# A change to a kernel

A Trainium2 kernel in Tile. Each change is traced through the code before it is run; then its result is given, and at the end why.

## The inputs

From the reference program:

~~~python
D_MODEL = 1024
BATCH = 1
SEQ = 128
DEPTH = 2
DEC_BATCH = 1
DEC_SEQ = 512
PAST_LEN = 256
GRID_W = 64
HEAD_DIM = 64
N_Q_HEADS = 8
N_KV_HEADS = 2
GQA_GROUP = N_Q_HEADS // N_KV_HEADS
ATTN_W = N_Q_HEADS * HEAD_DIM
KV_W = N_KV_HEADS * HEAD_DIM
ROPE_AXIS_PAIRS = HEAD_DIM // 4
ROPE_THETA = 10000.0
Q_BLOCK = 128
SSM_W = D_MODEL // 2
SSM_GROUP = 16
N_SSM_GROUPS = SSM_W // SSM_GROUP
STATE_P = 64
DT_MIN = 1e-3
DT_MAX = 1e-1
FOURIER_W = D_MODEL // 2
FOURIER_GROUPS = 4
FOURIER_GW = FOURIER_W // FOURIER_GROUPS
N_BRANCH = 3
D_IN = ATTN_W + 2 * KV_W + SSM_W + FOURIER_W + N_BRANCH * D_MODEL
SPLITS = [ATTN_W, ATTN_W + KV_W, ATTN_W + 2 * KV_W, ATTN_W + 2 * KV_W + SSM_W,
          ATTN_W + 2 * KV_W + SSM_W + FOURIER_W]
D_FF = ((8 * D_MODEL // 3 + 127) // 128) * 128
CONV_W = 3
EPS = 1e-6
ALPHA = (2 * DEPTH) ** 0.25
BETA = (8 * DEPTH) ** -0.25
kernel_name = "hybrid_diffusion_prefix_trunk_step"
~~~

The reference program's inputs, by name, type and shape:

~~~text
x_prompt: float32 [1, 128, 1024]
x_sample: float32 [1, 512, 1024]
c: float32 [1, 1024]
cache_k: float32 [1, 2, 256, 2, 64]
cache_v: float32 [1, 2, 256, 2, 64]
state_ssm: float32 [1, 2, 2, 32, 64, 2]
c_ctx: float32 [1024]
w_ada: float32 [2, 1024, 6144]
b_ada: float32 [2, 6144]
w_in: float32 [2, 1024, 4864]
q_norm_g: float32 [2, 64]
k_norm_g: float32 [2, 64]
ssm_a_re: float32 [2, 2, 32, 64]
ssm_a_im: float32 [2, 2, 32, 64]
ssm_log_dt: float32 [2, 2, 32]
ssm_b_re: float32 [2, 2, 32, 64, 16]
ssm_b_im: float32 [2, 2, 32, 64, 16]
ssm_c_re: float32 [2, 2, 32, 16, 64]
ssm_c_im: float32 [2, 2, 32, 16, 64]
ssm_d: float32 [2, 512]
w_glu: float32 [2, 512, 512]
b_glu: float32 [2, 512]
w_br_attn: float32 [2, 512, 1024]
w_br_ssm: float32 [2, 512, 1024]
w_br_four: float32 [2, 512, 1024]
w_out: float32 [2, 1024, 1024]
ln1_g: float32 [2, 1024]
ln1_b: float32 [2, 1024]
w_up: float32 [2, 1024, 5632]
conv_w: float32 [2, 3, 5632]
conv_b: float32 [2, 5632]
w_down: float32 [2, 2816, 1024]
ln2_g: float32 [2, 1024]
ln2_b: float32 [2, 1024]
~~~

## The kernel

This version passes the check below. Parts that the changes do not touch are left out, as marked.

~~~python
import math
from contextlib import ExitStack
import numpy as np
import concourse.bass as bass
import concourse.tile as tile
from concourse import mybir
from concourse._compat import with_exitstack
F32 = mybir.dt.float32
F32R = mybir.dt.float32r
I32 = mybir.dt.int32
AF = mybir.ActivationFunctionType
OP = mybir.AluOpType
AX = mybir.AxisListType
PSUM = bass.MemoryType.PSUM
DRAM = bass.MemoryType.DRAM
P = 128
NL = 2
D = 1024
KT = 8
NTOK = 640
HW = (256, 384)
HS = (slice(0, 256), slice(256, 640))
HB = (0, 256, 640)
NPR = 128
NFF = 22
ALPHA = (2 * NL) ** 0.25
EPS = 1e-6
SEG = {0: [(0, 128, 0), (128, 256, 1)], 1: [(0, 384, 1)]}
NCH = 80
VP = 65
class Trunk:
    def __init__(self, ctx, tc, ins, outs):
        self.ctx, self.tc, self.nc = ctx, tc, tc.nc
        self.i, self.o = ins, outs
        tp = tc.tile_pool
        self.const = ctx.enter_context(tp(name="const", bufs=1))
        self.wp = ctx.enter_context(tp(name="wp", bufs=1))
        self.main = ctx.enter_context(tp(name="main", bufs=1))
        self.small = ctx.enter_context(tp(name="small", bufs=1))
# ... lines 40 to 54 stand in the diff
        self.mmx = n
        def off():
            self.mmx = 0
        st.callback(off)
        return st
    def ld(self, dst, src):
        return self.nc.sync.dma_start(dst, src)
    def split(self, h, l, src):
        nc = self.nc
        nc.scalar.copy(h, src)
        nc.vector.tensor_tensor(l, src, h.bitcast(F32), OP.subtract)
    def wunit(self, src, n=1024):
        raw = self.wp.tile([P, 1024], F32, name="wraw", tag="wraw", bufs=3)
        self.ld(raw[:, :n], src)
        h = self.wp.tile([P, 1024], F32R, name="wh", tag="wh", bufs=4)
        l = self.wp.tile([P, 1024], F32R, name="wl", tag="wl", bufs=4)
        self.split(h[:, :n], l[:, :n], raw[:, :n])
        return h, l
    def mm3(self, ps, pairs):
        mm = self.nc.tensor.matmul
        n = len(pairs)
        for j, (wh, wl, xh, xl) in enumerate(pairs):
# ... lines 77 to 79 left out
    def stream(self, tiles, operand, consume, lag):
        loaded = {}
        n = len(tiles)
        def go(j, half):
            key, src, width, offs = tiles[j]
            if src not in loaded:
                loaded[src] = self.wunit(self.usrc(src), width)
            h, l = loaded[src]
            pairs = []
# ... lines 89 to 100 stand in the diff
        name, idx = src
        ap = self.i[name]
# ... lines 103 to 109 stand in the diff
        nc.vector.tensor_scalar(out.bitcast(I32), a.bitcast(I32), -1.0, float(0x5F3759DF), op0=OP.mult, op1=OP.add)
        nc.vector.tensor_scalar(a, v, -0.5, None, op0=OP.mult)
        for _ in range(iters):
            nc.vector.tensor_tensor(b, out, out, OP.mult)
            nc.vector.tensor_tensor(b, b, a, OP.mult)
            nc.vector.scalar_tensor_tensor(out, b, 1.5, out, OP.add, OP.mult)
    def constants(self):
        nc, c = self.nc, self.const
        self.ident = c.tile([P, P], F32, name="ident")
        self.ld(self.ident, self.i["ident"])
        self.ones = c.tile([P, P], F32, name="ones")
        nc.vector.memset(self.ones, 1.0 / D)
        self.x0 = None
    def silu_c(self):
        nc, s = self.nc, self.small
        cv = s.tile([P, KT, 2], F32, name="cv")
        self.ld(cv, self.i["cvec"])
        t = s.tile([P, KT, 2], F32, name="cvt")
        nc.scalar.activation(t, cv, AF.Tanh, scale=0.5)
# ... lines 129 to 133 left out
        for l in range(NL):
            self.mod.append(s.tile([P, 6, KT, 2], F32, name=f"mod{l}"))
            b = s.tile([P, 6, KT], F32, name=f"bada{l}")
            self.ld(b, self.i["b_ada"][l])
            self.bada.append(b)
        self.adar = s.tile([P, 256], F32, name="adar")
# ... lines 140 to 155 stand in the diff
        src = pt[:, :256].rearrange("p (h j q) -> p h j q", h=2, j=4)
# ... lines 157 to 162 stand in the diff
        return t
    def derive_u(self, l):
        nc, s, m = self.nc, self.small, self.mod[l]
        sc = s.tile([P, KT, 2], F32, name=f"su{l}")
# ... lines 167 to 189 left out
    def modsplit(self, src, half, sc, sh, dt, uh, ul):
        nc = self.nc
        t = self.main.tile([P, 384], F32, name="ut", tag="ut", bufs=2)[:, :HW[half]]
        for a, b, v in SEG[half]:
            nc.scalar.activation(uh[:, dt, a:b], src[:, a:b], AF.Identity, bias=sh[:, dt, v:v + 1], scale=sc[:, dt, v:v + 1])
            nc.vector.tensor_scalar(t[:, a:b], src[:, a:b], sc[:, dt, v:v + 1], sh[:, dt, v:v + 1], op0=OP.mult, op1=OP.add)
        nc.vector.tensor_tensor(ul[:, dt], t, uh[:, dt].bitcast(F32), OP.subtract)
    def utiles(self):
        t = {}
        for half in range(2):
# ... lines 200 to 243 stand in the diff
        s = self.small
        p = self.prep
# ... lines 246 to 248 left out
        with tc.tile_pool(name="zoh", bufs=1, side="right") as z:
# ... lines 250 to 351 left out
    def ssm_prep(self, l):
# ... lines 353 to 357 left out
        gl = slice(l * 32, (l + 1) * 32)
        with tc.tile_pool(name=f"prep{l}", bufs=1, side="right") as z, tc.tile_pool(name=f"prps{l}", bufs=1, space=PSUM, side="right") as zp:
            raw = {}
            for n in ("b_re", "b_im", "c_re", "c_im"):
                raw[n] = z.tile([P, 32, 16], F32, name=n)
                self.ld(raw[n], self.i[n][l])
            br, bi, cr, ci = (raw[n] for n in ("b_re", "b_im", "c_re", "c_im"))
# ... lines 365 to 376 left out
            t1 = z.tile([P, 32, 16], F32, name="pt1")
            f = [self.fzero[:, ri, gl].unsqueeze(2).broadcast_to((P, 32, 16)) for ri in range(2)]
            for ri, (x, y, op) in enumerate(((br, bi, OP.subtract), (bi, br, OP.add))):
                V.tensor_tensor(t1, f[0], x, OP.mult)
                V.tensor_tensor(bb[:, ri, :32], f[1], y, OP.mult)
                V.tensor_tensor(bb[:, ri, :32], t1, bb[:, ri, :32], op)
            for d in range(2):
                r = slice(64 * d, 64 * d + 64)
# ... lines 385 to 391 stand in the diff
                def lb(tab):
                    return tab[:, gg].unsqueeze(3).broadcast_to(shp)
                def nb(x):
                    return x[:, gs].unsqueeze(2).broadcast_to(shp)
                def prod(tab, out, ri, a, b, op):
                    ta = z.tile([P, 4, 8, 16], F32, name="pa", tag="pa", bufs=2)
# ... lines 398 to 407 left out
                for hh in range(2):
                    pt = zp.tile([P, 512], F32, name="ptp", tag="ptp", bufs=2)
# ... lines 410 to 438 left out
        for ch in range(8):
# ... lines 440 to 452 left out
        gl = slice(l * 32, (l + 1) * 32)
# ... lines 454 to 466 left out
    def ssm_out(self, l, z, zp, V, U, yd):
        nc = self.nc
        fw, bw = slice(0, 64), slice(64, 128)
        for hf in range(2):
            Y = z.tile([P, 16, NCH], F32, name="Yh", tag="Yh", bufs=1)
            for c4 in range(4):
# ... lines 473 to 485 left out
                for t in range(8):
                    src = pd[g0:g0 + 4, :, (7 - t) * 16:(7 - t) * 16 + P].rearrange("g n q -> n g q")
# ... lines 488 to 504 left out
    def layer(self, l):
        nc, tc = self.nc, self.tc
        st = ExitStack()
        u = self.u
        i = self.i
        sd = self.dram.tile([512, 8, NCH], F32, name=f"sd{l}")
        yd = self.dram.tile([512, 8, NCH], F32, name=f"yd{l}")
        td = self.dram.tile([24, P, NTOK], F32, name=f"td{l}")
        def uop(half, kt, key):
            return u[half, "h"][:, kt], u[half, "l"][:, kt]
# ... lines 515 to 520 stand in the diff
        sre = {}
        def take_s(ct, half, ps):
            if half == 0:
                sre[ct] = z.tile([P, 8, NCH], F32, name="sre", tag="sre", bufs=2)
            nc.scalar.copy(sre[ct][:, :, HB[half] // 8:HB[half + 1] // 8], ps.rearrange("p (c t) -> p t c", t=8))
            if half == 1:
                self.ld(sd[ct * P:(ct + 1) * P], sre[ct])
        self.stream([wz(j) for j in range(4)], uop, take_s, 1)
        U = z.tile([P, 32, NCH], F32, name="U")
        for t in range(8):
            self.ld(U[t * 16:(t + 1) * 16], sd[:, t, :].rearrange("(g n) c -> n g c", n=16))
        X = self.main.tile([P, 5248], F32, name="Vst", tag="X", bufs=1)
        V = X.rearrange("p (s q) -> p s q", q=64)
# ... lines 534 to 566 stand in the diff
            src = yb[:, ct, :, HB[half] // 8:HB[half + 1] // 8].rearrange("p t c -> p c t")
            t3 = t.rearrange("p (c t) -> p c t", t=8)
            nc.vector.scalar_tensor_tensor(t3, t3, 1.0, src, OP.add, OP.mult)
            nc.scalar.activation(sh[half][:, ct], t, AF.Copy, scale=0.25)
            nc.vector.scalar_tensor_tensor(sl[half][:, ct], t, 0.25, sh[half][:, ct].bitcast(F32), OP.mult, OP.subtract)
# ... lines 572 to 583 stand in the diff
                if first:
                    nc.vector.scalar_tensor_tensor(acc, t, 1.0, ps, OP.add, OP.mult)
# ... lines 586 to 588 left out
                if last:
                    self.split(mh[half, "h"][:, dt], mh[half, "l"][:, dt], acc)
            self.stream([(dt, ("w_br", (l, bi, dt // 2)), 1024, [(dt % 2) * 512 + kt * P for kt in range(4)]) for dt in range(8)],
                        operand, take, 1)
# ... lines 593 to 606 stand in the diff
        self.ln[l] = self.lnp(l)
        g1, g2, a2, c2 = self.derive(l)
        r = self.main.tile([P, 5248], F32, name="rt", tag="X", bufs=1)
        rh = [r[:, KT * HB[h]:KT * HB[h + 1]].rearrange("p (k t) -> p k t", k=KT) for h in range(2)]
# ... lines 611 to 617 stand in the diff
                x = rh[half][:, dt, a:b]
                nc.vector.scalar_tensor_tensor(x, ps[:, a:b], g[:, dt, v:v + 1], x, OP.mult, OP.add)
        def take_out(dt, half, ps):
            resid(dt, half, ps, g1)
            self.ln_add(lst, half, rh[half], dt)
            if dt == KT - 1:
                if not u2:
                    u2.update(self.utiles())
                self.ln_finish(lst[half], rh[half], half, a2, c2, self.ln[l][:, 0], self.ln[l][:, 1], u2)
        self.stream([(dt, ("w_out", (l, dt)), 1024, [kt * P for kt in range(8)]) for dt in range(8)],
                    lambda half, kt, key: (mh[half, "h"][:, kt], mh[half, "l"][:, kt]), take_out, 2)
# ... lines 629 to 637 stand in the diff
            nc.gpsimd.tensor_scalar(r[:, dt], r[:, dt], g[:, dt:dt + 1], b[:, dt:dt + 1], op0=OP.mult, op1=OP.add)
        if out is not None:
            self.ld(out[:, :, HS[half]], r)
    def fourier(self, l, uop, wz, fh, fl):
        nc, tc = self.nc, self.tc
        with tc.tile_pool(name=f"fou{l}", bufs=1, side="right") as z, tc.tile_pool(name=f"foup{l}", bufs=1, space=PSUM, side="right") as zp:
            fT = z.tile([P, 4, NTOK], F32, name="fT")
            def take_f(j, half, ps):
                nc.scalar.copy(fT[:, j - 4, HS[half]], ps)
            self.stream([wz(4 + j) for j in range(4)], uop, take_f, 1)
            cd = z.tile([P, 256], F32, name="cd")
            self.ld(cd, self.i["dft_c"])
            lp = z.tile([P, 2, P], F32, name="lp")
            self.ld(lp, self.i["dft_p"])
            ls = z.tile([P, 4, 2, 258], F32, name="ls")
            self.ld(ls, self.i["dft_s"])
            for g in range(4):
                ab = z.tile([P, 5, 256], F32, name="ab", tag="ab", bufs=2)
                for tt in range(5):
                    ps = zp.tile([P, 512], F32, name="psa", tag="psa", bufs=3)
                    nc.tensor.matmul(ps[:, :256], fT[:, g, tt * P:(tt + 1) * P], cd, start=True, stop=True)
                    nc.scalar.copy(ab[:, tt], ps[:, :256])
                f = z.tile([P, NTOK], F32, name="fo", tag="fo", bufs=2)
                ps = zp.tile([P, 512], F32, name="psp", tag="psa", bufs=3)
                for q in range(2):
                    nc.tensor.matmul(ps[:, :P], ab[:, 0, q * P:(q + 1) * P], lp[:, q], start=q == 0, stop=q == 1)
                nc.scalar.copy(f[:, :P], ps[:, :P])
                pq = []
                for q in range(2):
                    ps = zp.tile([P, 512], F32, name="psq", tag="psa", bufs=3)
                    for kt in range(4):
                        nc.tensor.matmul(ps[:, :258], ab[:, 1 + kt, q * P:(q + 1) * P], ls[:, kt, q], start=kt == 0, stop=kt == 3)
                    pq.append(ps)
                qs = z.tile([P, 258], F32, name="qs", tag="qs", bufs=2)
                nc.scalar.copy(qs, pq[1][:, :258])
                nc.vector.tensor_tensor(f[:, P:P + 257], pq[0][:, :257], qs[:, :257], OP.add)
# ... lines 674 to 680 stand in the diff
        def lhs(tt, n, kt):
# ... lines 682 to 804 stand in the diff
        nb = 1 if nk == 1 else 2
        S = zp.tile([P, 2, 512], F32, name="S", tag="S", bufs=2)
        for b in range(nb):
            k0 = 0 if nk == 1 else P + b * 384
            for hl in range(2):
                nc.tensor.matmul(S[:, b, :w], q, kt[:, hl, k0:k0 + w], start=hl == 0, stop=hl == 1)
        sv = S[:, :nb, :w]
        st = z.tile([P, 4], F32, name="st", tag="st", bufs=4)
        nc.vector.tensor_reduce(st[:, 0:1], sv, AX.XY, OP.max)
        nc.vector.tensor_scalar(st[:, 1:2], st[:, 0:1], -0.125, None, op0=OP.mult)
        p = z.tile([P, 768], F32, name="prob", tag="prob", bufs=2)
        pv = p[:, :nb * w].rearrange("p (b w) -> p b w", b=nb)
        nc.scalar.activation(pv, sv, AF.Exp, bias=st[:, 1:2], scale=0.125, accum_out=st[:, 2:3])
        nc.vector.reciprocal(st[:, 3:4], st[:, 2:3])
# ... lines 819 to 825 stand in the diff
    def ffn(self, l, u2, rh, resid, g2):
        nc, tc = self.nc, self.tc
# ... lines 828 to 837 stand in the diff
                pst, act = {}, {}
                def take_up(j, half, ps):
# ... lines 840 to 842 left out
                    A, B = pst.pop((j, 0)), pst.pop((j, 1))
# ... lines 844 to 896 left out
        return ap
    def run(self, layers=NL):
# ... lines 899 to 926 stand in the diff
@with_exitstack
def trunk_kernel(ctx, tc, ins, outs, layers=NL):
    Trunk(ctx, tc, ins, outs).run(layers)
OUTS = {
    "y": (P, KT, NTOK),
    "k": (NL, P, P),
# ... lines 933 to 935 left out
def _layout(a):
    f = np.float32
    A = {k: np.asarray(v) for k, v in a.items()}
# ... lines 939 to 945 left out
    def units(w, n):
# ... lines 947 to 961 left out
    t1 = np.repeat(c, 2, axis=1)
    t2 = np.stack([-s, s], -1).reshape(n, 64)
    r["rope"] = np.stack([t1, t2], 0).reshape(2, 4, P, 64).transpose(2, 0, 1, 3).astype(f)
    for nm, src in (("ck", "cache_k"), ("cv", "cache_v")):
# ... lines 966 to 971 left out
    for nm in ("b_re", "b_im"):
        r[nm] = A["ssm_" + nm].transpose(0, 1, 3, 2, 4).reshape(NL, P, 32, 16)
    for nm in ("c_re", "c_im"):
# ... lines 975 to 991 left out
    cv = np.concatenate([A["conv_w"], A["conv_b"][:, None]], 1).reshape(NL, 4, 2, NFF, P)
# ... lines 993 to 1003 left out
def _collect(res):
    y = res["y"].transpose(1, 0, 2).reshape(D, NTOK).T
    yp = np.ascontiguousarray(y[:NPR])[None]
# ... lines 1007 to 1011 left out
def kernel(**inputs):
    import concourse.bacc as _bacc
    import concourse.tile as _tile
# ... lines 1015 to 1017 left out
    for name, a in _layout(inputs).items():
        arrays[f"in_{name}_dram"] = a
# ... lines 1020 to 1026 stand in the diff
~~~

## The check

Each version is built for the chip and then run in the instruction-level simulator with its race detector on. The run must end, and the outputs must be finite and agree with the reference within bounds. A version can fail by a data race, a semaphore race, a deadlock, NaN or inf, wrong values, a read of memory that it has not written, or a refusal by the build. The simulator fills memory that was never written with NaN and refuses most reads of bytes that still belong to an earlier tile. Tile gives a tile its slot at its first write; tiles of one tag take their slots in the order in which the code first writes them, while other ready work may be reordered; a deadlock over slots is found when the kernel is built. The race detector takes semaphore waits and drains, with what follows from them, as order. Queue order serves between TensorE's matmuls and transposes, except in the row-tile case below; on another engine it does not order a compute instruction's write after an earlier compute instruction's read, whatever the distance. It also counts as data races, when nothing orders them, two engines on one PSUM bank and 32-partition quadrant, reads included; two matmuls from different row tiles of one tiling mode into one bank and quadrant; and two Pool instructions in which different Q7 cores both read or both write the same 16 partitions, the cores being counted from each operand's start partition. A wait on an engine's compute instruction covers its earlier compute instructions. Most reads of SBUF or PSUM bytes last written under another tensor's name are refused, padding included.

## Change 1, to the kernel above

~~~diff
--- before.py
+++ after.py
@@ -40,15 +40,12 @@
         self.ps = ctx.enter_context(tp(name="ps", bufs=1, space=PSUM))
         self.dram = ctx.enter_context(tp(name="scr", bufs=1, space=DRAM))
         self.engs = [self.nc.vector, self.nc.gpsimd]
-    def psum(self, tag, shape=(P, 512), pool=None, bufs=None):
-        b = {"sd": 1}.get(tag, bufs)
-        return (pool or self.ps).tile(list(shape), F32, name="ps_" + tag, tag=tag, bufs=b)
-    def mmbank(self):
+    def mmbank(self, nm):
         k = self.mmi % (2 + self.mmx)
         self.mmi += 1
         if k < 2:
-            return self.ps.tile([P, 512], F32, name="ps_mm", tag="mm", bufs=2)
-        return self.mmpool.tile([P, 512], F32, name="ps_mx", tag="mx", bufs=self.mmx)
+            return self.ps.tile([P, 512], F32, name="mm_" + nm, tag="mm", bufs=2)
+        return self.mmpool.tile([P, 512], F32, name="mm_" + nm, tag="mx", bufs=self.mmx)
     def mmextra(self, n):
         st = ExitStack()
         self.mmpool = st.enter_context(self.tc.tile_pool(name=f"mmx{self.mmi}", bufs=1, space=PSUM))
@@ -89,12 +86,13 @@
             for kt, o in enumerate(offs):
                 xh, xl = operand(half, kt, key)
                 pairs.append((h[:, o:o + P], l[:, o:o + P], xh, xl))
-            ps = self.mmbank()
+            ps = self.mmbank(src[0])
             self.mm3(ps[:, :HW[half]], pairs)
             consume(key, half, ps[:, :HW[half]])
         for j in range(n + lag):
             if j < n:
                 go(j, 0)
+            self.fill()
             if j >= lag:
                 go(j - lag, 1)
     def usrc(self, src):
@@ -103,7 +101,7 @@
         for k in idx:
             ap = ap[k]
         return ap
-    def rsqrt(self, out, v, tmp, shape_n, iters=3):
+    def rsqrt(self, out, v, tmp, iters=3):
         nc = self.nc
         a, b = tmp
         nc.vector.tensor_scalar(a.bitcast(I32), v.bitcast(I32), 1, None, op0=OP.logical_shift_right)
@@ -140,16 +138,17 @@
         nc.vector.memset(self.adar, 0.0)
     def ada(self, l, vec):
         nc = self.nc
-        ps = self.psum("sd")
+        ps = self.adp.tile([P, 512], F32, name="adps", tag="ad", bufs=1)
         for kt in range(KT):
             raw = self.wp.tile([P, 1024], F32, name="araw", tag="wraw", bufs=3)
             self.ld(raw, self.i["w_ada"][l][vec][kt])
             for j in range(4):
                 nc.tensor.matmul(ps[32 * j:32 * j + 2, :256], self.cs[:, kt, :], raw[:, 256 * j:256 * (j + 1)],
                                  start=kt == 0, stop=kt == KT - 1, tile_position=(0, 32 * j))
+            yield
         for j in range(4):
             nc.scalar.copy(self.adar[32 * j:32 * j + 2, :], ps[32 * j:32 * j + 2, :256])
-        pt = self.psum("sd")
+        pt = self.adp.tile([P, 512], F32, name="adpt", tag="ad", bufs=1)
         for h in range(2):
             nc.tensor.transpose(pt[:, h * P:(h + 1) * P], self.adar[:, h * P:(h + 1) * P], self.ident)
         m = self.mod[l][:, vec]
@@ -157,6 +156,19 @@
         for v in range(2):
             nc.vector.tensor_tensor(m[:, :, v].rearrange("p (j h) -> p h j", h=2), src[:, :, :, v],
                                     self.bada[l][:, vec].rearrange("p (j h) -> p h j", h=2), OP.add)
+        yield
+    def fill(self, n=1):
+        while n and self.fillers:
+            if next(self.fillers[0], "end") == "end":
+                self.fillers.pop(0)
+            else:
+                n -= 1
+    def adpool(self, names):
+        st = ExitStack()
+        self.adp = st.enter_context(self.tc.tile_pool(name=f"adp{self.mmi}", bufs=1, space=PSUM))
+        self.fillers = [self.ada(l, v) for l, v in names]
+        st.callback(lambda: self.fill(1 << 30))
+        return st
     def lnp(self, l):
         t = self.small.tile([P, 4, KT], F32, name=f"lnp{l}")
         self.ld(t, self.i["lnp"][l])
@@ -200,44 +212,53 @@
             for n in ("h", "l"):
                 t[half, n] = self.main.tile([P, KT, HW[half]], F32R, name=f"u{n}{half}", tag=f"U{half}", bufs=2)
         return t
-    def ln_begin(self):
-        return {}
+    def shift(self, r):
+        nc = self.nc
+        n = r.shape[2]
+        s = self.main.tile([P, 384], F32, name="shs", tag="lns", bufs=4)[:, :n]
+        nc.gpsimd.tensor_tensor(s, r[:, 0], r[:, 1], OP.add)
+        for dt in range(2, KT):
+            nc.gpsimd.tensor_tensor(s, s, r[:, dt], OP.add)
+        ps = self.mmbank("shift")
+        nc.tensor.matmul(ps[:, :n], self.ones, s, start=True, stop=True)
+        for dt in range(KT):
+            nc.vector.tensor_tensor(r[:, dt], r[:, dt], ps[:, :n], OP.subtract)
     def ln_add(self, st, half, r, dt):
         nc = self.nc
-        if dt == 1:
-            s = st[half] = self.main.tile([P, 384], F32, name="lns", tag="lns", bufs=2)[:, :HW[half]]
-            nc.vector.tensor_tensor(s, r[:, 0], r[:, 1], OP.add)
-        elif dt > 1:
-            s = st[half]
-            nc.vector.tensor_tensor(s, s, r[:, dt], OP.add)
-    def ln_half(self, st, r):
+        n = HW[half]
+        sq = self.main.tile([P, 384], F32, name="lnsq", tag="lnsq", bufs=2)[:, :n]
+        eng = nc.gpsimd if dt < 6 else nc.vector
+        if dt == 0:
+            st[half] = [self.main.tile([P, 384], F32, name=f"ln{x}", tag="lns", bufs=4)[:, :n] for x in "sq"]
+            s, q = st[half]
+            nc.scalar.activation(q, r[:, 0], AF.Square)
+            return
+        s, q = st[half]
+        nc.scalar.activation(sq, r[:, dt], AF.Square)
+        eng.tensor_tensor(s, r[:, 0] if dt == 1 else s, r[:, dt], OP.add)
+        eng.tensor_tensor(q, q, sq, OP.add)
+    def ln_half(self, st, n):
         nc, m = self.nc, self.main
-        nt = r.shape[2] // P
-        n = nt * P
-        ps = self.psum("sd")
-        nc.tensor.matmul(ps[:, :n], self.ones, st, start=True, stop=True)
-        q = m.tile([P, 384], F32, name="lnq", tag="lns", bufs=2)[:, :n]
-        for dt in range(KT):
-            nc.vector.tensor_tensor(r[:, dt], r[:, dt], ps[:, :n], OP.subtract)
-            sq = m.tile([P, 384], F32, name="lnsq", tag="lnsq", bufs=2)[:, :n]
-            nc.scalar.activation(sq, r[:, dt], AF.Square)
-            if dt == 0:
-                q0 = sq
-            elif dt == 1:
-                nc.vector.tensor_tensor(q, q0, sq, OP.add)
-            else:
-                nc.vector.tensor_tensor(q, q, sq, OP.add)
-        pv = self.psum("sd")
-        for j in range(nt):
-            nc.tensor.matmul(pv[:, j:j + 1], q[:, j * P:(j + 1) * P], self.ones[:, 0:1], start=True, stop=True)
-        w = m.tile([P, 4, 4], F32, name="lnw", tag="lnw", bufs=2)
-        v, rs, t1, t2 = (w[:, k, :nt] for k in range(4))
-        nc.vector.tensor_scalar(v, pv[:, :nt], EPS / ALPHA ** 2, None, op0=OP.add)
-        self.rsqrt(rs, v, (t1, t2), 3)
-        pr = self.psum("sd")
-        for j in range(nt):
-            nc.tensor.matmul(pr[:, j * P:(j + 1) * P], w[:, 1, j:j + 1].broadcast_to((P, P)), self.ident, start=True, stop=True)
-        return pr
+        s, q = st
+        nt = n // P
+        pv = self.mmbank("lnv")
+        for k, x in enumerate((s, q)):
+            for j in range(nt):
+                nc.tensor.matmul(pv[:, 4 * k + j:4 * k + j + 1], x[:, j * P:(j + 1) * P], self.ones[:, 0:1], start=True, stop=True)
+        w = m.tile([P, 6, 4], F32, name="lnw", tag="lnw", bufs=2)
+        mu, v, rs, t1, t2, nm = (w[:, k, :nt] for k in range(6))
+        nc.vector.tensor_copy(mu, pv[:, :nt])
+        nc.vector.tensor_tensor(t1, mu, mu, OP.mult)
+        nc.vector.scalar_tensor_tensor(v, pv[:, 4:4 + nt], EPS / ALPHA ** 2, t1, OP.add, OP.subtract)
+        self.rsqrt(rs, v, (t1, t2))
+        nc.vector.tensor_tensor(nm, mu, rs, OP.mult)
+        out = []
+        for x in (2, 5):
+            pr = self.mmbank("lnb")
+            for j in range(nt):
+                nc.tensor.matmul(pr[:, j * P:(j + 1) * P], w[:, x, j:j + 1].broadcast_to((P, P)), self.ident, start=True, stop=True)
+            out.append(pr[:, :n])
+        return out
     def ssm_scalars(self):
         nc, tc = self.nc, self.tc
         G = NL * 32
@@ -385,7 +406,7 @@
                 V.tensor_copy(bz[r, d], bb[r])
             for ch in range(8):
                 g0 = ch * 4
-                eng = self.engs[ch % 2]
+                eng = self.engs[int(ch % 4 == 3)]
                 gs = slice(g0, g0 + 4)
                 gg = slice(l * 32 + g0, l * 32 + g0 + 4)
                 shp = (P, 4, 8, 16)
@@ -515,6 +536,7 @@
         def wz(j):
             return (j, ("wz", (l, j)), 1024, [kt * P for kt in range(8)])
         mx = self.mmextra(2)
+        ad = self.adpool([(0, v) for v in (2, 3, 4, 5)] if l == 0 else [])
         s1 = ExitStack()
         z = s1.enter_context(tc.tile_pool(name=f"ssm{l}", bufs=1, side="right"))
         zp = s1.enter_context(tc.tile_pool(name=f"ssmp{l}", bufs=1, space=PSUM, side="right"))
@@ -534,33 +556,33 @@
         self.ssm_scan(l, z, zp, V, U)
         self.ssm_out(l, z, zp, V, U, yd)
         s1.close()
+        gt = {}
+        def take_gate(j, half, ps):
+            if half == 0:
+                gt[j] = self.main.tile([P, NTOK], F32, name="gt", tag="gt", bufs=3)
+            nc.scalar.activation(gt[j][:, HS[half]], ps, AF.Tanh, scale=0.5)
+            if half == 1:
+                self.ld(td[j - 8], gt[j])
+        self.stream([wz(16 + j) for j in range(16)], uop, take_gate, 1)
         br = st.enter_context(tc.tile_pool(name=f"br{l}", bufs=1, side="right"))
+        def brtiles(nm):
+            return [br.tile([P, 4, HW[h]], F32R, name=f"{nm}{h}", tag=f"BR{h}", bufs=3) for h in range(2)]
         s1 = ExitStack()
         z = s1.enter_context(tc.tile_pool(name=f"glu{l}", bufs=1, side="right"))
         yb = z.tile([P, 4, 8, NCH], F32, name="yb")
         for ct in range(4):
             self.ld(yb[:, ct], yd[ct * P:(ct + 1) * P])
-        gh = [br.tile([P, 4, HW[h]], F32R, name=f"gh{h}", tag=f"BR{h}", bufs=3) for h in range(2)]
-        glo = [br.tile([P, 4, HW[h]], F32R, name=f"gl{h}", tag=f"BR{h}", bufs=3) for h in range(2)]
+        gh, glo = ([z.tile([P, 4, HW[h]], F32R, name=f"{n}{h}") for h in range(2)] for n in ("gh", "gl"))
         for half in range(2):
             for ct in range(4):
                 src = yb[:, ct, :, HB[half] // 8:HB[half + 1] // 8].rearrange("p t c -> p c t")
                 h = gh[half][:, ct].rearrange("p (c t) -> p c t", t=8)
                 nc.scalar.copy(h, src)
                 nc.vector.tensor_tensor(glo[half][:, ct].rearrange("p (c t) -> p c t", t=8), src, h.bitcast(F32), OP.subtract)
-        gt = {}
-        def take_gate(j, half, ps):
-            if half == 0:
-                gt[j] = self.main.tile([P, NTOK], F32, name="gt", tag="gt", bufs=2)
-            nc.scalar.activation(gt[j][:, HS[half]], ps, AF.Tanh, scale=0.5)
-            if half == 1:
-                self.ld(td[j - 8], gt[j])
-        self.stream([wz(8 + j) for j in range(24)], uop, take_gate, 1)
         bg = self.small.tile([P, 4], F32, name=f"bg{l}")
         self.ld(bg, i["b_glu"][l])
         nc.vector.tensor_scalar(bg, bg, 0.5, None, op0=OP.mult)
-        sh = [br.tile([P, 4, HW[h]], F32R, name=f"sh{h}", tag=f"BR{h}", bufs=3) for h in range(2)]
-        sl = [br.tile([P, 4, HW[h]], F32R, name=f"sl{h}", tag=f"BR{h}", bufs=3) for h in range(2)]
+        sh, sl = brtiles("sh"), brtiles("sl")
         def take_glu(ct, half, ps):
             t = z.tile([P, 384], F32, name="glut", tag="glut", bufs=2)[:, :HW[half]]
             nc.scalar.activation(t, ps, AF.Tanh, scale=0.25, bias=bg[:, ct:ct + 1])
@@ -572,12 +594,19 @@
         self.stream([(ct, ("w_glu", (l, ct // 2)), 1024, [(ct % 2) * 512 + kt * P for kt in range(4)]) for ct in range(4)],
                     lambda half, kt, key: (gh[half][:, kt], glo[half][:, kt]), take_glu, 1)
         s1.close()
+        fh, fl = brtiles("fh"), brtiles("fl")
+        self.fourier(l, uop, wz, fh, fl)
+        z = st.enter_context(tc.tile_pool(name=f"att{l}", bufs=1, side="right"))
+        QT, KTt, vt = self.qkv(l, z)
+        self.stream([wz(8 + j) for j in range(8)], uop, take_gate, 1)
+        ad.close()
+        mx.close()
         m = {}
         def branch(bi, first, last, operand, mh=None):
             tl = {}
             def take(dt, half, ps):
                 if half == 0:
-                    tl[dt] = self.main.tile([P, NTOK], F32, name="tl", tag="tl", bufs=2)
+                    tl[dt] = self.main.tile([P, NTOK], F32, name="tl", tag="gt", bufs=3)
                     self.ld(tl[dt], td[bi * 8 + dt])
                 t = tl[dt][:, HS[half]]
                 acc = m["t"][:, dt, HS[half]]
@@ -593,14 +622,9 @@
         xm = self.main.tile([P, 5248], F32, name="mt", tag="X", bufs=1)
         m["t"] = xm[:, :5120].rearrange("p (k t) -> p k t", t=NTOK)
         branch(1, True, False, lambda half, kt, key: (sh[half][:, kt], sl[half][:, kt]))
-        fh = [br.tile([P, 4, HW[h]], F32R, name=f"fh{h}", tag=f"BR{h}", bufs=3) for h in range(2)]
-        fl = [br.tile([P, 4, HW[h]], F32R, name=f"fl{h}", tag=f"BR{h}", bufs=3) for h in range(2)]
-        self.fourier(l, uop, wz, fh, fl)
-        mx.close()
         branch(2, False, False, lambda half, kt, key: (fh[half][:, kt], fl[half][:, kt]))
-        ah = [br.tile([P, 4, HW[h]], F32R, name=f"ah{h}", tag=f"BR{h}", bufs=3) for h in range(2)]
-        al = [br.tile([P, 4, HW[h]], F32R, name=f"al{h}", tag=f"BR{h}", bufs=3) for h in range(2)]
-        self.attention(l, ah, al)
+        ah, al = brtiles("ah"), brtiles("al")
+        self.attention(l, QT, KTt, vt, ah, al)
         mh = self.utiles()
         branch(0, False, True, lambda half, kt, key: (ah[half][:, kt], al[half][:, kt]), mh)
         st.close()
@@ -611,7 +635,9 @@
         xsrc = self.i["xt"] if l == 0 else self.xd
         for half in range(2):
             self.ld(rh[half], xsrc[:, :, HS[half]])
-        lst = self.ln_begin()
+        for half in range(2):
+            self.shift(rh[half])
+        lst = {}
         u2 = {}
         def resid(dt, half, ps, g):
             for a, b, v in SEG[half]:
@@ -629,9 +655,10 @@
         self.ffn(l, u2, rh, resid, g2)
     def ln_finish(self, s, r, half, a, c, g, b, u, out=None):
         nc = self.nc
-        pr = self.ln_half(s, r)
+        pr, pn = self.ln_half(s, HW[half])
         for dt in range(KT):
-            nc.vector.tensor_tensor(r[:, dt], r[:, dt], pr[:, :HW[half]], OP.mult)
+            nc.vector.tensor_tensor(r[:, dt], r[:, dt], pr, OP.mult)
+            nc.vector.tensor_tensor(r[:, dt], r[:, dt], pn, OP.subtract)
             if u is not None:
                 self.modsplit(r[:, dt], half, a, c, dt, u[half, "h"], u[half, "l"])
         for dt in range(KT):
@@ -674,7 +701,7 @@
                 nc.vector.tensor_tensor(f[:, P + 257:][:, ::-1], pq[0][:, 1:256], qs[:, 1:256], OP.subtract)
                 for half in range(2):
                     self.split(fh[half][:, g], fl[half][:, g], f[:, HS[half]])
-    def attention(self, l, ah, al):
+    def qkv(self, l, z):
         nc, tc, i = self.nc, self.tc, self.i
         V = nc.vector
         u = self.u
@@ -682,123 +709,124 @@
             half = int(tt >= 2)
             a = tt * P - HB[half]
             return u[half, n][:, kt, a:a + P]
-        with tc.tile_pool(name=f"att{l}", bufs=1, side="right") as z:
-            KTt = z.tile([P, 2, 2, 896], F32R, name="KTt")
-            vt = z.tile([P, 7, P], F32, name="vt")
-            QT = []
-            with tc.tile_pool(name=f"qkv{l}", bufs=1, side="right") as y, \
-                    tc.tile_pool(name=f"qkvp{l}", bufs=1, space=PSUM, side="right") as yp:
-                rt = y.tile([P, 2, 4, 64], F32, name="rope")
-                self.ld(rt, i["rope"])
-                gq = y.tile([P, 2, 2, 64], F32, name="gq")
-                self.ld(gq, i["qkg"][l].partition_broadcast(P))
-                tab = {}
-                for w in range(2):
-                    for q in range(2):
-                        tab[w, q] = y.tile([P, 4, 64], F32, name=f"rt{w}{q}")
-                        V.tensor_tensor(tab[w, q], rt[:, q], gq[:, w, q].unsqueeze(1).broadcast_to((P, 4, 64)), OP.mult)
-                self.ld(vt[:, 5:7], i["cv"][l])
-                ck = y.tile([P, 2, P], F32, name="ck")
-                self.ld(ck, i["ck"][l])
-                def ksplit(src, kt0):
-                    ks = y.tile([P, 2, 2, 2, 64], F32R, name="ks", tag="ks", bufs=2)
-                    s = src.rearrange("p (k d) -> p k d", k=2).unsqueeze(2).broadcast_to((P, 2, 2, 64))
-                    nc.scalar.copy(ks[:, 0], s)
-                    V.tensor_tensor(ks[:, 1], s, ks[:, 0].bitcast(F32), OP.subtract)
-                    pt = yp.tile([P, 512], F32, name="ptk", tag="ptk", bufs=2)
-                    for hl in range(2):
-                        for kv in range(2):
-                            nc.tensor.transpose(pt[:, (kv * 2 + hl) * P:(kv * 2 + hl + 1) * P],
-                                                ks[:, hl, kv].rearrange("p a d -> p (a d)").bitcast(F32), self.ident)
-                    nc.scalar.copy(KTt[:, :, :, kt0 * P:(kt0 + 1) * P], pt.rearrange("p (k h t) -> p k h t", k=2, h=2))
-                for c in range(2):
-                    ksplit(ck[:, c], 5 + c)
-                def project(chunk):
-                    units = [self.wunit(i["wqkv"][l][chunk][h]) for h in range(2)]
-                    nh = 2 if chunk == 2 else 4
-                    raw = y.tile([P, 5, 256], F32, name="qraw", tag="qraw", bufs=2)
-                    ms = y.tile([P, 5, 4], F32, name="ms", tag="ms", bufs=2)
+        KTt = z.tile([P, 2, 2, 896], F32R, name="KTt")
+        vt = z.tile([P, 7, P], F32, name="vt")
+        QT = [self.main.tile([P, 8, HW[h]], F32R, name=f"qt{h}", tag=f"U{h}", bufs=2) for h in range(2)]
+        with tc.tile_pool(name=f"qkv{l}", bufs=1, side="right") as y, \
+                tc.tile_pool(name=f"qkvp{l}", bufs=1, space=PSUM, side="right") as yp:
+            rt = y.tile([P, 2, 4, 64], F32, name="rope")
+            self.ld(rt, i["rope"])
+            gq = y.tile([P, 2, 2, 64], F32, name="gq")
+            self.ld(gq, i["qkg"][l].partition_broadcast(P))
+            tab = {}
+            for w in range(2):
+                for q in range(2):
+                    tab[w, q] = y.tile([P, 4, 64], F32, name=f"rt{w}{q}")
+                    V.tensor_tensor(tab[w, q], rt[:, q], gq[:, w, q].unsqueeze(1).broadcast_to((P, 4, 64)), OP.mult)
+            self.ld(vt[:, 5:7], i["cv"][l])
+            ck = y.tile([P, 2, P], F32, name="ck")
+            self.ld(ck, i["ck"][l])
+            def ksplit(src, kt0):
+                ks = y.tile([P, 2, 2, 2, 64], F32R, name="ks", tag="ks", bufs=2)
+                s = src.rearrange("p (k d) -> p k d", k=2).unsqueeze(2).broadcast_to((P, 2, 2, 64))
+                nc.scalar.copy(ks[:, 0], s)
+                V.tensor_tensor(ks[:, 1], s, ks[:, 0].bitcast(F32), OP.subtract)
+                pt = yp.tile([P, 512], F32, name="ptk", tag="ptk", bufs=2)
+                for hl in range(2):
+                    for kv in range(2):
+                        nc.tensor.transpose(pt[:, (kv * 2 + hl) * P:(kv * 2 + hl + 1) * P],
+                                            ks[:, hl, kv].rearrange("p a d -> p (a d)").bitcast(F32), self.ident)
+                nc.scalar.copy(KTt[:, :, :, kt0 * P:(kt0 + 1) * P], pt.rearrange("p (k h t) -> p k h t", k=2, h=2))
+            for c in range(2):
+                ksplit(ck[:, c], 5 + c)
+            def project(chunk):
+                units = [self.wunit(i["wqkv"][l][chunk][h]) for h in range(2)]
+                nh = 2 if chunk == 2 else 4
+                raw = y.tile([P, 5, 256], F32, name="qraw", tag="qraw", bufs=2)
+                ms = y.tile([P, 5, 4], F32, name="ms", tag="ms", bufs=2)
+                for tt in range(5):
+                    ps = self.mmbank("qkv")
+                    k = 0
+                    for kt in range(8):
+                        h, lo = units[kt // 4]
+                        c0 = (kt % 4) * 256
+                        for lt, w in ((lhs(tt, "h", kt), h), (lhs(tt, "h", kt), lo), (lhs(tt, "l", kt), h)):
+                            nc.tensor.matmul(ps[:, :256], lt, w[:, c0:c0 + 256], start=k == 0, stop=k == 23)
+                            k += 1
+                    nc.scalar.copy(raw[:, tt], ps[:, :256])
+                    sq = y.tile([P, 256], F32, name="sq", tag="t2", bufs=2)
+                    nc.scalar.activation(sq[:, :nh * 64], ps[:, :nh * 64], AF.Square, scale=0.125)
+                    V.tensor_reduce(ms[:, tt, :nh], sq[:, :nh * 64].rearrange("p (h d) -> p h d", d=64), AX.X, OP.add)
+                return raw, ms
+            def finish(chunk, raw, ms):
+                nh = 2 if chunk == 2 else 4
+                rs = y.tile([P, 5, 4], F32, name="rs", tag="rs", bufs=2)
+                ta = y.tile([P, 2, 5, 4], F32, name="rta", tag="rta", bufs=2)
+                V.tensor_scalar(ms[:, :, :nh], ms[:, :, :nh], EPS, None, op0=OP.add)
+                self.rsqrt(rs[:, :, :nh], ms[:, :, :nh], (ta[:, 0, :, :nh], ta[:, 1, :, :nh]))
+                x = raw[:, :, :nh * 64].rearrange("p t (h d) -> p t h d", d=64)
+                V.tensor_tensor(x, x, rs[:, :, :nh].unsqueeze(3).broadcast_to((P, 5, nh, 64)), OP.mult)
+                w = 1 if chunk == 2 else 0
+                V.tensor_tensor(x[:, 0], x[:, 0], gq[:, w, 0].unsqueeze(1).broadcast_to((P, nh, 64)), OP.mult)
+                for tt in range(1, 5):
+                    t2 = y.tile([P, 4, 64], F32, name="t2", tag="t2", bufs=2)
+                    xs = x[:, tt].rearrange("p h (i j) -> p h i j", j=2)[:, :, :, ::-1]
+                    s2 = tab[w, 1][:, tt - 1].rearrange("p (i j) -> p i j", j=2).unsqueeze(1).broadcast_to((P, nh, 32, 2))
+                    V.tensor_tensor(t2[:, :nh].rearrange("p h (i j) -> p h i j", j=2), xs, s2, OP.mult)
+                    V.tensor_tensor(x[:, tt], x[:, tt], tab[w, 0][:, tt - 1].unsqueeze(1).broadcast_to((P, nh, 64)), OP.mult)
+                    V.tensor_tensor(x[:, tt], x[:, tt], t2[:, :nh], OP.add)
+                if chunk == 2:
+                    self.ld(self.o["k"][l], raw[:, 0, :P])
+                    self.ld(self.o["v"][l], raw[:, 0, P:])
+                    nc.scalar.copy(vt[:, 0:5], raw[:, :, P:])
                     for tt in range(5):
-                        ps = yp.tile([P, 512], F32, name="psq", tag="psq", bufs=1)
-                        k = 0
-                        for kt in range(8):
-                            h, lo = units[kt // 4]
-                            c0 = (kt % 4) * 256
-                            for lt, w in ((lhs(tt, "h", kt), h), (lhs(tt, "h", kt), lo), (lhs(tt, "l", kt), h)):
-                                nc.tensor.matmul(ps[:, :256], lt, w[:, c0:c0 + 256], start=k == 0, stop=k == 23)
-                                k += 1
-                        nc.scalar.copy(raw[:, tt], ps[:, :256])
-                        sq = y.tile([P, 256], F32, name="sq", tag="t2", bufs=2)
-                        nc.scalar.activation(sq[:, :nh * 64], ps[:, :nh * 64], AF.Square, scale=0.125)
-                        V.tensor_reduce(ms[:, tt, :nh], sq[:, :nh * 64].rearrange("p (h d) -> p h d", d=64), AX.X, OP.add)
-                    return raw, ms
-                def finish(chunk, raw, ms):
-                    nh = 2 if chunk == 2 else 4
-                    rs = y.tile([P, 5, 4], F32, name="rs", tag="rs", bufs=2)
-                    ta = y.tile([P, 2, 5, 4], F32, name="rta", tag="rta", bufs=2)
-                    V.tensor_scalar(ms[:, :, :nh], ms[:, :, :nh], EPS, None, op0=OP.add)
-                    self.rsqrt(rs[:, :, :nh], ms[:, :, :nh], (ta[:, 0, :, :nh], ta[:, 1, :, :nh]), 20)
-                    x = raw[:, :, :nh * 64].rearrange("p t (h d) -> p t h d", d=64)
-                    V.tensor_tensor(x, x, rs[:, :, :nh].unsqueeze(3).broadcast_to((P, 5, nh, 64)), OP.mult)
-                    w = 1 if chunk == 2 else 0
-                    V.tensor_tensor(x[:, 0], x[:, 0], gq[:, w, 0].unsqueeze(1).broadcast_to((P, nh, 64)), OP.mult)
-                    for tt in range(1, 5):
-                        t2 = y.tile([P, 4, 64], F32, name="t2", tag="t2", bufs=2)
-                        xs = x[:, tt].rearrange("p h (i j) -> p h i j", j=2)[:, :, :, ::-1]
-                        s2 = tab[w, 1][:, tt - 1].rearrange("p (i j) -> p i j", j=2).unsqueeze(1).broadcast_to((P, nh, 32, 2))
-                        V.tensor_tensor(t2[:, :nh].rearrange("p h (i j) -> p h i j", j=2), xs, s2, OP.mult)
-                        V.tensor_tensor(x[:, tt], x[:, tt], tab[w, 0][:, tt - 1].unsqueeze(1).broadcast_to((P, nh, 64)), OP.mult)
-                        V.tensor_tensor(x[:, tt], x[:, tt], t2[:, :nh], OP.add)
-                    if chunk == 2:
-                        self.ld(self.o["k"][l], raw[:, 0, :P])
-                        self.ld(self.o["v"][l], raw[:, 0, P:])
-                        nc.scalar.copy(vt[:, 0:5], raw[:, :, P:])
-                        for tt in range(5):
-                            ksplit(raw[:, tt, :P], tt)
-                        return
-                    qt = self.main.tile([P, 4, NTOK], F32R, name="qt", tag="U1", bufs=2)
-                    QT.append(qt)
-                    for tt in range(5):
-                        qs = y.tile([P, 4, 2, 64], F32R, name="qs", tag="qs", bufs=2)
-                        nc.scalar.copy(qs[:, :, 0], x[:, tt])
-                        V.tensor_tensor(qs[:, :, 1], x[:, tt], qs[:, :, 0].bitcast(F32), OP.subtract)
-                        pt = yp.tile([P, 512], F32, name="ptq", tag="ptk", bufs=2)
-                        for h in range(4):
-                            nc.tensor.transpose(pt[:, h * P:(h + 1) * P], qs[:, h].rearrange("p a d -> p (a d)").bitcast(F32), self.ident)
-                        nc.scalar.copy(qt[:, :, tt * P:(tt + 1) * P], pt.rearrange("p (h t) -> p h t", h=4))
-                p2, p0 = project(2), project(0)
-                finish(2, *p2)
-                p1 = project(1)
-                finish(0, *p0)
-                finish(1, *p1)
-            with tc.tile_pool(name=f"attp{l}", bufs=1, space=PSUM, side="right") as zp, tc.tile_pool(name=f"atts{l}", bufs=1, side="right") as z:
-                groups = [("p", [0]), ("s", [0, 1]), ("s", [2, 3])]
-                for kind, qbs in groups:
-                    for pair in range(4):
-                        nk = 1 if kind == "p" else 6
-                        nq = len(qbs) * P
-                        PT = [z.tile([P, 6, 256], F32, name="PT", tag="PT", bufs=3) for _ in range(2)]
+                        ksplit(raw[:, tt, :P], tt)
+                    return
+                for tt in range(5):
+                    qs = y.tile([P, 4, 2, 64], F32R, name="qs", tag="qs", bufs=2)
+                    nc.scalar.copy(qs[:, :, 0], x[:, tt])
+                    V.tensor_tensor(qs[:, :, 1], x[:, tt], qs[:, :, 0].bitcast(F32), OP.subtract)
+                    pt = yp.tile([P, 512], F32, name="ptq", tag="ptk", bufs=2)
+                    for h in range(4):
+                        nc.tensor.transpose(pt[:, h * P:(h + 1) * P], qs[:, h].rearrange("p a d -> p (a d)").bitcast(F32), self.ident)
+                    o = tt * P - HB[tt >= 2]
+                    nc.scalar.copy(QT[tt >= 2][:, chunk * 4:chunk * 4 + 4, o:o + P], pt.rearrange("p (h t) -> p h t", h=4))
+            p2, p0 = project(2), project(0)
+            finish(2, *p2)
+            p1 = project(1)
+            finish(0, *p0)
+            finish(1, *p1)
+        return QT, KTt, vt
+    def attention(self, l, QT, KTt, vt, ah, al):
+        nc, tc = self.nc, self.tc
+        with tc.tile_pool(name=f"attp{l}", bufs=1, space=PSUM, side="right") as zp, tc.tile_pool(name=f"atts{l}", bufs=1, side="right") as z:
+            groups = [("p", [0]), ("s", [0, 1]), ("s", [2, 3])]
+            for kind, qbs in groups:
+                for pair in range(4):
+                    nk = 1 if kind == "p" else 6
+                    nq = len(qbs) * P
+                    PT = [z.tile([P, 6, 256], F32, name="PT", tag="PT", bufs=3) for _ in range(2)]
+                    for hh in range(2):
+                        hd = pair * 2 + hh
+                        kv = hd // 4
+                        for qi, qb in enumerate(qbs):
+                            tt = 0 if kind == "p" else 1 + qb
+                            q0 = tt * P - HB[tt >= 2]
+                            self.softmax(z, zp, QT[tt >= 2][:, hd, q0:q0 + P], KTt[:, kv], nk, PT[hh][:, :, qi * P:(qi + 1) * P])
+                    po = self.mmbank("pv")
+                    kv = pair // 2
+                    for kt in range(nk):
+                        vk = kt if kind == "p" else kt + 1
                         for hh in range(2):
-                            hd = pair * 2 + hh
-                            kv = hd // 4
-                            qt = QT[hd // 4]
-                            for qi, qb in enumerate(qbs):
-                                q0 = 0 if kind == "p" else P + qb * P
-                                self.softmax(z, zp, qt[:, hd % 4, q0:q0 + P], KTt[:, kv], nk, PT[hh][:, :, qi * P:(qi + 1) * P])
-                        po = zp.tile([P, 512], F32, name="po", tag="pt", bufs=1)
-                        kv = pair // 2
-                        for kt in range(nk):
-                            vk = kt if kind == "p" else kt + 1
-                            for hh in range(2):
-                                nc.tensor.matmul(po[64 * hh:64 * hh + 64, :nq], vt[:, vk, kv * 64:kv * 64 + 64], PT[hh][:, kt, :nq],
-                                                 start=kt == 0, stop=kt == nk - 1, tile_position=(0, 64 * hh), skip_group_check=True)
-                        t0 = 0 if kind == "p" else P + qbs[0] * P
-                        for half in range(2):
-                            o = HB[half]
-                            a, b = max(t0, o), min(t0 + nq, HB[half + 1])
-                            if a < b:
-                                self.split(ah[half][:, pair, a - o:b - o], al[half][:, pair, a - o:b - o],
-                                           po[:, a - t0:b - t0])
+                            nc.tensor.matmul(po[64 * hh:64 * hh + 64, :nq], vt[:, vk, kv * 64:kv * 64 + 64], PT[hh][:, kt, :nq],
+                                             start=kt == 0, stop=kt == nk - 1, tile_position=(0, 64 * hh), skip_group_check=True)
+                    t0 = 0 if kind == "p" else P + qbs[0] * P
+                    for half in range(2):
+                        o = HB[half]
+                        a, b = max(t0, o), min(t0 + nq, HB[half + 1])
+                        if a < b:
+                            self.split(ah[half][:, pair, a - o:b - o], al[half][:, pair, a - o:b - o],
+                                       po[:, a - t0:b - t0])
     def softmax(self, z, zp, q, kt, nk, dst):
         nc = self.nc
         w = P if nk == 1 else 384
@@ -819,7 +847,7 @@
         nc.vector.tensor_scalar(p[:, :nb * w], p[:, :nb * w], st[:, 3:4], None, op0=OP.mult)
         for b in range(0, nk, 3):
             n = min(3, nk - b)
-            pt = zp.tile([P, 512], F32, name="pt", tag="pt", bufs=1)
+            pt = zp.tile([P, 512], F32, name="pt", tag="pt", bufs=2)
             for j in range(n):
                 nc.tensor.transpose(pt[:, j * P:(j + 1) * P], p[:, (b + j) * P:(b + j + 1) * P], self.ident)
             nc.scalar.copy(dst[:, b:b + n], pt[:, :n * P].rearrange("p (j t) -> p j t", j=n))
@@ -828,10 +856,10 @@
         cw = self.small.tile([P, 2 * NFF, 4], F32, name=f"cw{l}")
         self.ld(cw, self.i["conv"][l])
         chunks = [(0, 8), (8, 16), (16, 22)]
-        lst = self.ln_begin()
+        lst = {}
         last = l == NL - 1
         nu = {}
-        with tc.tile_pool(name=f"ffn{l}", bufs=1, side="right") as z, self.mmextra(5):
+        with tc.tile_pool(name=f"ffn{l}", bufs=1, side="right") as z, self.mmextra(5), self.adpool([(l + 1, v) for v in range(6)] if l + 1 < NL else []):
             for ci, (c0, c1) in enumerate(chunks):
                 n = c1 - c0
                 hh = {(half, x): z.tile([P, 8, HW[half]], F32R, name="hh", tag=f"hh{half}", bufs=3) for half in range(2) for x in "hl"}
@@ -899,28 +927,28 @@
         nc, tc = self.nc, self.tc
         self.wbd, self.wcd, self.pd = {}, {}, {}
         self.mmi = self.mmx = 0
+        self.fillers = []
         self.ln = {}
         self.constants()
         self.silu_c()
-        self.ada(0, 1)
-        self.ada(0, 0)
+        with self.adpool([(0, 1), (0, 0)]):
+            pass
         xs = self.main.tile([P, 5248], F32, name="xs", tag="X", bufs=1)
         xs = [xs[:, KT * HB[h]:KT * HB[h + 1]].rearrange("p (k t) -> p k t", k=KT) for h in range(2)]
         for half in range(2):
             self.ld(xs[half], self.i["xt"][:, :, HS[half]])
         with tc.tile_pool(name="prept", bufs=1, side="right") as self.prep:
             self.ssm_scalars()
-            for l in range(NL):
-                self.ssm_prep(l)
+            self.ssm_prep(0)
+            late = tc.cur_priority
+            tc.cur_priority += 4000
+            self.ssm_prep(1)
+            tc.cur_priority = late
         sc, sh = self.derive_u(0)
         self.u = self.utiles()
         for half in range(2):
             for dt in range(KT):
                 self.modsplit(xs[half][:, dt], half, sc, sh, dt, self.u[half, "h"], self.u[half, "l"])
-        for vec in (2, 3, 4, 5):
-            self.ada(0, vec)
-        for vec in range(6):
-            self.ada(1, vec)
         self.xd = self.dram.tile([P, KT, NTOK], F32, name="xd")
         for l in range(layers):
             self.layer(l)
@@ -1020,7 +1048,7 @@
         ins[name] = nc.dram_tensor(f"in_{name}_dram", a.shape, mybir.dt.from_np(a.dtype), kind="ExternalInput").ap()
     for name, shape in OUTS.items():
         outs[name] = nc.dram_tensor(f"out_{name}_dram", shape, F32, kind="ExternalOutput").ap()
-    with _tile.TileContext(nc) as tc:
+    with _tile.TileContext(nc, schedule_with_timeline_sim=True) as tc:
         trunk_kernel(tc, ins, outs)
     r = _run(nc, [arrays], core_ids=[0])
     return _collect({n: r.results[0][f"out_{n}_dram"] for n in OUTS})
~~~

### Trace

1. The diff, hunk by hunk.
 - `psum` is removed (tag "sd", 1 bank). `mmbank` takes a name.
 - `stream` calls `self.fill()` once per trip.
 - `rsqrt` loses `shape_n`.
 - `ada` becomes a generator on pool `adp`, tag "ad", 1 bank. `fill` and `adpool` are new.
 - `shift` is new, and `ln_add` and `ln_half` are rewritten: tag "lns" goes from 2 to 4, and `lnw` becomes [P,6,4].
 - In `ssm_prep`, `eng` is Pool only for ch%4==3.
 - `layer`: `ad` opens after `mx`. Gate tiles 16..31 stream before `br` opens. gh/gl move to pool `glu`. Fourier, `qkv` and gate tiles 8..15 now come before `branch(1)`. "tl" shares tag "gt", bufs=3.
 - `attention` is split into `qkv` and `attention`. QT uses tags U0/U1. `po` comes from `mmbank`, and "pt" gets 2 banks.
 - `ffn` opens an `adpool`.
 - `run`: `ssm_prep(1)` gets a priority offset, and the ada calls move. `TileContext` gets a flag.

2. PSUM banks, limit 8. Fourier: mm 2 + mx 2 + ad 1 + psa 3 = 8. `qkv`: 2+2+1+2 = 7. Attention, after `ad.close()` and `mx.close()`: mm 2 + S 2x2 + pt 2 = 8. FFN: 2+5+1 = 8. In the SSM section "sd" (1) is exchanged for "ad" (1). The banks fit.

3. Does the generator drain in time? Each `ada` has 8+1 yields. In `run`, `with self.adpool([(0, 1), (0, 0)]): pass` drains both by its callback, which is registered after the pool and so runs before the pool closes. `derive_u(0)` finds vectors 0 and 1 written. Vectors 2..5 are drained by `ad.close()` at the latest, ahead of `self.derive(l)`. The place in `ffn` where layer 1's vectors 0 and 1 are first read is left out.

4. Ada's single bank: `ps` is written by 8x4 matmuls and read by 4 copies into `adar`. `pt` then takes the bank, and the next vector's `ps` follows `pt`'s last read. No cycle.

5. LN algebra. w indices are mu 0, v 1, rs 2, t1 3, t2 4, nm 5, and the loop `for x in (2, 5)` picks rs and nm. v = E[q] + eps/alpha² - mu². The result r*rs - mu*rs matches the old (r-mu)*rs. At dt=0 only q is written; at dt=1, s = r0+r1. `shift` subtracts a per-token mean, to which the following norm is insensitive. The Pool instructions touch SBUF only. Reads `pv[:, :nt]` and `pv[:, 4:4+nt]` are both written by N=1 matmuls; every one has start, which per the Trainium skill's PSUM page clears bits and not data, so the earlier columns survive.

6. LN slots. "lns": shs0 and shs1 are freed by their matmuls; q0, s0, q1, s1 make four live on four slots. `pv`, `pr`, `pn` on two mm banks: pn takes pv's bank after mu and v have been read. That closes.

7. QT on U0/U1, bufs=2. u[h,"h"] and u[h,"l"] fill both slots and are read again by `self.stream([wz(8 + j) for j in range(8)], uop, ...)`, after `finish(0)` writes QT in code order. Is this a cycle? The QT copy waits for the gate stream's matmuls. These need wraw/wh/wl, mm/mx and gt. Everything ahead of them in those tags belongs to `project(1)` or earlier, or to the `ada` loads that `fill` puts between them. `project(1)` needs a third qraw slot, freed by `finish(2)`, which writes KTt, vt and outputs but no QT. Taken alone, the gate stream may be scheduled ahead and u freed. No cycle here.

8. Tag BR{h}, `bufs=3`, in the new order of first writes: `sh, sl = brtiles("sh"), brtiles("sl")`, then `fh, fl = brtiles("fh"), brtiles("fl")`. gh and gl no longer use the tag. For BR0:
 - sh0 takes slot 0 and sl0 slot 1, written in `take_glu`.
 - fh0 takes slot 2, at Fourier g=0, half=0: `self.split(fh[half][:, g], fl[half][:, g], f[:, HS[half]])`.
 - fl0 needs a fourth slot, so it waits until one of sh0, sl0 and fh0 is released.
 The last reader of sh0 and sl0 is `branch(1, True, False, lambda ...: (sh[half][:, kt], sl[half][:, kt]))`; fh0 is read by `branch(2, ...)`, which reads fl0 too. In the old order that ran before Fourier; now it comes after Fourier, `qkv` and a gate stream. The question is whether those matmuls can be scheduled ahead of the blocked subtract, as in step 7.

9. What branch(1) needs. Its 8 dt x 2 halves take 16 mm tiles, in code order behind those of `project` (3 chunks x 5 = 15 `mmbank("qkv")` tiles) and the gate stream. A project bank is freed by `nc.scalar.copy(raw[:, tt], ps[:, :256])` and the Square, so `raw` and `sq` need space in pool `qkv{l}`.

10. Where is that space? Right side, above `br`:
 - Fourier: fT 10240 bytes, cd 1024, lp 1024, ls 8256, ab 2x5120, fo 2x2560, qs 2x1032, about 38 KB from offset 0.
 - att: KTt 14336 + vt 3584 = 17920 from the same offset 0.
 - qkv{l} then begins at 17920: rope 2048, gq 1024, four tables 4096, ck 1024, ks 4096, then qraw from about 30208 to 40448 if laid out in code order.
 The whole qkv pool begins inside Fourier's range, and qraw falls on fo and qs. `qkvp{l}` also takes two of the right-side banks that `foup{l}` held.

11. Can Fourier's tiles be released without fl? f of g=0 is held by the pending subtract. g=1 takes the second "fo" slot and is also held, since its fl write goes to the same unallocated fl0. g=2 needs a third fo and cannot get one. So `nc.scalar.copy(f[:, :P], ps[:, :P])` of g=2 waits, its psa bank stays taken, and g=3's matmuls never finish; fT, ab and the psa banks stay alive. The qkv pools overlay them and cannot be filled.

12. The cycle: fl0's slot waits for sh0's or sl0's last read in branch(1). Branch(1)'s mm tiles wait behind project's 15 tiles, of which only a few fit in mm 2 + mx 2 banks. Project's copies need the region of Fourier's tiles. Fourier's tiles wait for fl0. BR1 has the same shape with sh1 and fl1. The way out of step 7 is absent, because the releasing work shares mm slots with blocked work. Reordering ready instructions does not help; none on the cycle is ready.

13. Was four on three ever survivable? In the old code gh, gl, sh, sl also shared three slots. There sl0 waited for gh0's or gl0's last read at ct=3, half 0, the sixth mm tile; four banks, two of them recycled by the tanh copies into two glut slots, reached it. Here the release lies 15 project and 16 gate tiles away, behind a pool reuse, so that relief does not extend.

14. Remaining places. gt: two live at lag 1, three slots. td: keys 16..31 go to td[8..23], 8..15 to td[0..7], all written before branches read. Pools close in stack order on each side. Main grows by about 0.5 KiB. Hidden callers of `psum` or `rsqrt` cannot be judged.

15. Weighing: steps 8 to 12 give a slot cycle that stands on every schedule and is met while the kernel is built, in layer 0, ahead of any numeric check. Nothing printed points to an earlier refusal. The forecast is a deadlock over the BR slots.

Verdict before the run: it deadlocks (chance of passing: 4 in 100).

### Result

The version deadlocked.

~~~text
DeadlockException: Deadlock detected!
Tile wh_4989 (needed by I-4991, InstTensorCopy from kernel.py::61) is waiting for a slot of tag 'wh' (without tag= or offset=, a tile's tag is its name) of pool 'wp' (bufs=4); all of that tag's slots are held by wh_4590, wh_4596, wh_4749, wh_4755.
Tile araw_5337 (needed by I-5338, InstDMACopy from kernel.py::58) is waiting for a slot of tag 'wraw' of pool 'wp' (bufs=3); all of that tag's slots are held by wraw_4987, wraw_4993, wraw_5304.
Tile fl0_4106 (needed by I-4420, InstTensorTensor from kernel.py::62) is waiting for a slot of tag 'BR0' of pool 'br0' (bufs=3); all of that tag's slots are held by fh0_4104, sh0_3910, sl0_3912.
Tile fl1_4107 (needed by I-4422, InstTensorTensor from kernel.py::62) is waiting for a slot of tag 'BR1' of pool 'br0' (bufs=3); all of that tag's slots are held by fh1_4105, sh1_3911, sl1_3913.
Tile fo_4478 (needed by I-4482, InstTensorCopy from kernel.py::691) is waiting for a slot of tag 'fo' (without tag= or offset=, a tile's tag is its name) of pool 'fou0' (bufs=2); all of that tag's slots are held by fo_4400, fo_4439.
Tile psq_4522 (needed by I-4523, InstMatmult from kernel.py::696) is waiting for a slot of tag 'psa' of pool 'foup0' (bufs=3); all of that tag's slots are held by psp_4479, psp_4518, psq_4483.
Tile mm_qkv_4718 (needed by I-4719, InstMatmult from kernel.py::754) is waiting for a slot of tag 'mm' of pool 'ps' (bufs=2); all of that tag's slots are held by mm_qkv_4602, mm_qkv_4631.
Tile mm_qkv_4790 (needed by I-4791, InstMatmult from kernel.py::754) is waiting for a slot of tag 'mx' of pool 'mmx0' (bufs=2); all of that tag's slots are held by mm_qkv_4660, mm_qkv_4689.
If the tiles on a line above must be live at the same time, raise bufs= for their tag or give some of them another tag.
  line 1051, in kernel: with _tile.TileContext(nc, schedule_with_timeline_sim=True) as tc:
~~~

## Trying a fix

Steps 8 and 12 found this: fl0_4106 and fl1_4107 wait on BR0 and BR1, whose sh and sl holders are read only by the late branch(1). Moving branch(1) ahead of Fourier needs no extra bytes; a fourth BR slot would add 10240 bytes per partition.

~~~diff
--- before.py
+++ after.py
@@ -595,11 +595,4 @@
                     lambda half, kt, key: (gh[half][:, kt], glo[half][:, kt]), take_glu, 1)
         s1.close()
-        fh, fl = brtiles("fh"), brtiles("fl")
-        self.fourier(l, uop, wz, fh, fl)
-        z = st.enter_context(tc.tile_pool(name=f"att{l}", bufs=1, side="right"))
-        QT, KTt, vt = self.qkv(l, z)
-        self.stream([wz(8 + j) for j in range(8)], uop, take_gate, 1)
-        ad.close()
-        mx.close()
         m = {}
         def branch(bi, first, last, operand, mh=None):
@@ -623,4 +616,11 @@
         m["t"] = xm[:, :5120].rearrange("p (k t) -> p k t", t=NTOK)
         branch(1, True, False, lambda half, kt, key: (sh[half][:, kt], sl[half][:, kt]))
+        fh, fl = brtiles("fh"), brtiles("fl")
+        self.fourier(l, uop, wz, fh, fl)
+        z = st.enter_context(tc.tile_pool(name=f"att{l}", bufs=1, side="right"))
+        QT, KTt, vt = self.qkv(l, z)
+        self.stream([wz(8 + j) for j in range(8)], uop, take_gate, 1)
+        ad.close()
+        mx.close()
         branch(2, False, False, lambda half, kt, key: (fh[half][:, kt], fl[half][:, kt]))
         ah, al = brtiles("ah"), brtiles("al")
~~~

Branch(1) needs only sh, sl and td rows 8 to 15, all written earlier, so it can release the slots that fl0 and fl1 need without passing through Fourier or qkv. Bank and SBUF totals stay as they were. The remaining risks are the QT tiles, which wait for the later gate stream to release U0 and U1, and a hidden race or numeric fault in the rewritten norm. A pass is more likely than not. Chance of passing: 72 in 100.

The patched version passed the check.

The run confirms that the reorder cures the slot cycle with `bufs=3` unchanged; the patched version was not run on a chip. It gives up the placing of Fourier, `qkv` and the last eight gate tiles ahead of `branch(1)`.

Two claims of the try are too narrow. `take_glu` reads sh as well: `sh[half][:, ct].bitcast(F32), OP.mult, OP.subtract`. Branch(1) also needs the `"w_br"` weights, with `wraw`, `wh` and `wl` slots, matmul banks and `mt`.

## Why change 1 failed

By the check's rule, tiles of one tag are first written in the order in which the code writes them. A held slot comes free only when its holder's remaining reads and writes can run without the tile that waits for it.

Before the change, `branch(1, ...)` stood ahead of the first writes of fh and fl. The release of sh and sl then lay behind none of the work that a missing fl could block.

On a chip. The build stops while the instructions are being ordered, so no program exists and nothing reaches a chip.

The trace in hindsight. The forecast was right. Steps 8, 9 and 12 decided it and hold: the four first writes on three slots, and the release queued behind the blocked work. Step 11 is right about the `fo` and `psa` slots but wrong that fT stays alive. The message shows g=3's `psp_4518` holding a `psa` slot, so g=3's five `psa` tiles, whose matmuls are the last readers of fT, had already been written and released. The `fo` tiles still hold their space, so the cycle stands. The recounts also hold: 37968 bytes for Fourier, 17920 for att, 15 project and 16 gate tiles, and the sixth tile in step 13.

Steps 10 and 12 rest on a presumed pool layout, which the message fits but does not name. Step 9 left out the `wh` queue, which the message shows as full too.

The passing run of the patched version settles that the QT order of step 7 and the left-out read of step 3 do no harm under this check.

To carry over. When a block is moved ahead of the last reader of tiles that share its tag, list that tag's first writes in code order against `bufs`. Then check whether the releasing reader itself waits, through another tag such as `mm`, through the reuse of a pool's space or through its data, for the work that would be blocked.
